# A change to a kernel

A Trainium2 kernel in Tile for eight cores. Each change is traced through the code before it is run; then its result is given, and at the end why.

## The inputs

From the reference program:

~~~python
D_MODEL = 1024
BATCH = 1
SEQ = 512
DEPTH = 2
HEAD_DIM = 64
GRID_W = 64
Q_BLOCK = 128
EPS = 1e-6
NEG_BIG = -1e30
F_MIN = 1e-6
A_HEADS = 6
A_KV_HEADS = 2
ROPE_THETA = 10000.0
B_HEADS = 4
B_KEY_DIM = 64
B_CHUNK = 64
C_HEADS = 6
C_KV_HEADS = 2
C_BRANCHES = ((128, 1), (512, 4), (2048, 16))
D_FF = 2816
CONV_W = 3
A_W = A_HEADS * HEAD_DIM
B_W = B_HEADS * HEAD_DIM
B_K = B_HEADS * B_KEY_DIM
C_W = C_HEADS * HEAD_DIM
MIX_W = A_W + B_W + C_W
SPLITS = (A_W, A_KV_HEADS * HEAD_DIM, A_KV_HEADS * HEAD_DIM,
          B_K, B_K, B_K, B_W, B_W,
          C_W, C_KV_HEADS * HEAD_DIM, C_KV_HEADS * HEAD_DIM)
IN_W = sum(SPLITS)
kernel_name = "hybrid_parallel_rope_hgrn2_dilated_encoder"
_drawn_inputs = setup_float32
def setup_float32(seed: int = 0) -> dict:
    key = jax.random.key(0)
    ks = jax.random.split(key, 20)
    nrm = lambda k, shape, s: jax.random.normal(k, shape, jnp.float32) * s
    return {
        "x": nrm(ks[0], (BATCH, SEQ, D_MODEL), 1.0),
        "c": nrm(ks[1], (BATCH, D_MODEL), 1.0),
        "w_ada": nrm(ks[2], (DEPTH, D_MODEL, 6 * D_MODEL), D_MODEL ** -0.5),
        "b_ada": nrm(ks[3], (DEPTH, 6 * D_MODEL), 0.01),
        "norm_g": 1.0 + nrm(ks[4], (DEPTH, 2, D_MODEL), 0.01),
        "w_in": nrm(ks[5], (DEPTH, D_MODEL, IN_W), D_MODEL ** -0.5),
        "a_q_norm": 1.0 + nrm(ks[6], (DEPTH, HEAD_DIM), 0.01),
        "a_k_norm": 1.0 + nrm(ks[7], (DEPTH, HEAD_DIM), 0.01),
        "b_lb": nrm(ks[8], (2, DEPTH, B_K), 0.5),
        "b_out_norm": 1.0 + nrm(ks[9], (DEPTH, HEAD_DIM), 0.01),
        "c_q_norm": 1.0 + nrm(ks[10], (DEPTH, HEAD_DIM), 0.01),
        "c_k_norm": 1.0 + nrm(ks[11], (DEPTH, HEAD_DIM), 0.01),
        "w_out": nrm(ks[12], (DEPTH, MIX_W, D_MODEL), MIX_W ** -0.5),
        "w_up": nrm(ks[13], (DEPTH, D_MODEL, 2 * D_FF), D_MODEL ** -0.5),
        "conv_w": nrm(ks[14], (DEPTH, CONV_W, 2 * D_FF), CONV_W ** -0.5),
        "conv_b": nrm(ks[15], (DEPTH, 2 * D_FF), 0.01),
        "w_down": nrm(ks[16], (DEPTH, D_FF, D_MODEL), D_FF ** -0.5),
    }
def setup_float32(seed=0):
    import zlib
    import numpy as np
    out = dict(_drawn_inputs(seed))
    spreads = {}
    factors = {'norm_g': 4.774,
     'a_q_norm': 8.0,
     'a_k_norm': 8.0,
     'b_out_norm': 8.0,
     'c_q_norm': 8.0,
     'c_k_norm': 8.0,
     'conv_b': 7.222}
    for name, (base, spread) in spreads.items():
        noise = np.random.default_rng([zlib.crc32(name.encode()), seed]).standard_normal(out[name].shape)
        drawn = base * np.exp(spread * noise) if base else spread * noise
        out[name] = __import__('jax').numpy.asarray(drawn.astype(out[name].dtype))
    for name, factor in factors.items():
        out[name] = (out[name] * factor).astype(out[name].dtype)
    return out
def setup_inputs():
    return {k: jnp.asarray(v).astype(jnp.bfloat16) for k, v in setup_float32(0).items()}
~~~

## The kernel

This version passes the check below. Parts that the changes do not touch are left out, as marked.

~~~python
# ... lines 1 to 6 stand in the diff
BF = mybir.dt.bfloat16
F32 = mybir.dt.float32
F16 = mybir.dt.float16
U8 = mybir.dt.uint8
ALL = [list(range(8))]
EPS = 1e-6
NEG = -1e30
FLOOR = float(np.log(1e-6) - np.log1p(-1e-6))
STRIP = 640
NSC = 9
def input_shard_spec():
    return {
        "w_ada": (None, None, ("core_a", "core_b", "hbm")),
        "b_ada": (None, ("core_a", "core_b", "hbm")),
    }
def _core_tables():
    inv = 10000.0 ** (-np.arange(0, 32, 2, dtype=np.float64) / 32)
    t = np.arange(512)
    def tab(ts):
        ar = (ts // 64)[:, None] * inv
        ac = (ts % 64)[:, None] * inv
        c = np.concatenate([np.cos(ar), np.cos(ar), np.cos(ac), np.cos(ac)], 1)
        s = np.concatenate([-np.sin(ar), np.sin(ar), -np.sin(ac), np.sin(ac)], 1)
        return c, s
    slopes = 2.0 ** (-8.0 * np.arange(1, 7) / 6)
    rope = np.zeros((8, 128, 2, 6, 64))
    strip = np.zeros((8, 128, 3, STRIP))
    sca = np.zeros((8, 128, NSC))
    for r in range(8):
        g, h = r // 2, r % 2
        tiles = [t[128 * k:128 * k + 128] for k in range(4)]
        tiles += [256 * h + 128 * j + np.arange(128) for j in range(2)]
        for b, ts in enumerate(tiles):
            if g < 2:
                c, s = tab(ts)
                rope[r, :, 0, b], rope[r, :, 1, b] = c, s
            else:
                rope[r, :, 0, b] = 1.0
        if g >= 2:
            d = np.abs(256 * h + np.arange(128)[:, None] - np.arange(STRIP)[None] + 128)
            cnt = (d <= 64) * 1.0 + ((d <= 256) & (d % 4 == 0)) + ((d <= 1024) & (d % 16 == 0))
            lc = np.where(cnt > 0, np.log(np.maximum(cnt, 1.0)), NEG)
            for e in range(3):
                strip[r, :, e] = np.maximum(lc - slopes[3 * (g - 2) + e] * d, NEG)
        sca[r, :, 0:7] = np.array([1.0 if g < 2 else 0.0, 0.0 if g < 2 else 1.0, 1.0 - h, float(h),
                                   -float(h), 1.0 - 2 * h, 2.0 * h - 1])[None]
        low = np.arange(128) < 64
        sca[r, :, 7] = np.where(low, -1.0, 1.0)
        sca[r, :, 8] = low
    per = np.concatenate([sca, rope.reshape(8, 128, 768)], 2)
    return per.astype(np.float32), strip.reshape(8, 128, 3 * STRIP).astype(np.float32)
def _masks():
    i = np.arange(128)
    s, t = i[:, None] % 64, np.arange(64)[None, :]
    out = np.zeros((2, 128, 4, 64), np.uint8)
    side = np.zeros((2, 128, 3, 256), np.float16)
    u = np.arange(256)
    for h in range(2):
        out[h, :, 0] = (s // 8 == t // 8) & ((s <= t) if h == 0 else (s >= t))
        for n, m in enumerate((8, 16, 32)):
            same = s // (2 * m) == t // (2 * m)
            sl, tl = s % (2 * m) < m, t % (2 * m) < m
            out[h, :, n + 1] = same & ((sl & ~tl) if h == 0 else (~sl & tl))
        for n, m in enumerate((64, 128)):
            side[h, :, n] = (u % (2 * m) < m) == (h == 0)
        side[h, :, 2] = ((i < 64) == (h == 0))[:, None]
    return out.reshape(2, 128, 256), side.reshape(2, 128, 768)
class _Tile:
    def __init__(self, make, prev, name):
        self.make, self.prev, self.name, self.t, self.acc = make, prev, name, None, []
    def __getitem__(self, k):
        if self.t is None:
            self.t = self.make()
        return self.t[k]
class _Op:
    __slots__ = ("engs", "cost", "fn", "deps", "succ", "dma", "cp", "left", "ready", "end", "inst", "n", "lat", "prio")
class _Plan:
    def __init__(self):
        self.ops, self.tags = [], {}
    def tile(self, pool, shape, dt, name, tag=None, n=1, **kw):
# ... lines 87 to 92 left out
        hist.append(t)
        return t
    def add(self, engs, cost, fn, r=(), w=(), after=(), dma=0.0, lat=0.0, prio=0.0):
        o = _Op()
        o.engs = engs if isinstance(engs, tuple) else (engs,)
        o.cost = cost if isinstance(cost, tuple) else (cost,) * len(o.engs)
        o.fn, o.dma, o.lat, o.n, o.succ, o.inst, o.prio = fn, dma, lat, len(self.ops), [], None, prio
        deps = set(a for a in after if a is not None)
        for keys, wr in ((r, False), (w, True)):
            for key in keys:
                t, sub = key if isinstance(key, tuple) else (key, None)
                for p, psub, pw in t.acc:
                    if (wr or pw) and (sub is None or psub is None or sub == psub):
                        deps.add(p)
                if t.prev is not None:
                    deps.update(p for p, _, _ in t.prev.acc)
        for keys, wr in ((r, False), (w, True)):
            for key in keys:
                t, sub = key if isinstance(key, tuple) else (key, None)
                t.acc.append((o, sub, wr))
        deps.discard(o)
        o.deps = list(deps)
        for d in deps:
            d.succ.append(o)
        self.ops.append(o)
        return o
    def run(self):
# ... lines 120 to 128 left out
        while avail:
# ... lines 130 to 153 left out
            for s in o.succ:
                s.left -= 1
                s.ready = max(s.ready, o.end + (0.13 if s.engs == (e,) else 0.2))
                if not s.left:
                    avail.append(s)
            order.append((st, len(order), o, e))
# ... lines 160 to 165 left out
def kernel(tc, ins, outs):
    nc = tc.nc
    out = outs[0]
    pid = nc.partition_id()
    g, h, mx, kv = pid // 2, pid % 2, pid // 4, (pid // 2) % 2
# ... lines 171 to 179 left out
    V, S, G, T = nc.vector, nc.scalar, nc.gpsimd, nc.tensor
    ET = mybir.EngineType
    P = _Plan()
    DA = ("DVE", "ACT")
    with tc.sbuf_pool(name="sb", bufs=1) as sb, tc.psum_pool(name="ps", bufs=1) as pp, \
            tc.tile_pool(name="dr", bufs=1, space=bass.MemoryType.DRAM) as dp:
        def st(shape, dt, name, tag=None, n=1):
            return P.tile(sb, shape, dt, name, tag, n)
        def bank(tag, shape, dt=F32, n=1):
# ... lines 189 to 192 left out
            class _View:
                def __getitem__(self, k):
                    v = t[:, 0:size]
                    if pat:
                        v = v.rearrange(pat, **dict(zip("bc", shape[2:])))
# ... lines 198 to 209 left out
        def copy(e, o, i):
            return V.tensor_copy(o, i) if e == "DVE" else S.activation(o, i, AF.Copy)
# ... lines 212 to 215 left out
        def warm(n, after, rhs=None, key=None, into=None):
            pz = into or ps("S", [128, 512])
# ... lines 218 to 221 left out
            return P.add("PE", 0.23 * n, go, r=[idh, key or side], w=[pz.key], after=after)
        def load(dst, src, w, dma, r=(), after=(), eng="SP", dyn=False, gate=(), chain=False, prio=0.0):
            if chain:
                queued = dma
                if window[0] > 50:
                    after = tuple(after) + tuple(bulk[-1:])
                for b_ in reversed(bulk):
                    if queued >= window[0]:
                        gate = tuple(gate) + (b_,)
                        break
                    queued += b_.dma
            def go(e):
                i = (nc.sync if e == "SP" else nc.scalar).dma_start(out=dst(), in_=src())
                for gt in gate:
                    if gt is not None:
                        tc.add_manual_dep(i.ins, gt.inst.ins.name,
                                          mybir.DependencyInfo(mybir.DependencyClass.Sync, mybir.DependencyReason.DATA),
                                          reason="load window")
                return i
            o = P.add(eng, 0.5 if dyn else 0.4, go, r=r, w=w, after=tuple(after) + tuple(gate) , dma=dma, prio=prio)
            if chain:
                bulk.append(o)
            return o
        def coll(sends, shared, r, w, dma, lat=0.0):
            def go(e):
                gr, sh = sends(), shared()
                with tc.collective(replica_groups=ALL, shared_outs=[t for ts in sh for t in ts], sems=len(gr)) as cc:
                    incs = []
                    for sem, bc in zip(cc.sems, gr):
                        inc = 0
                        for o, i, kw in bc:
                            inc += cc.remote_dma_broadcast_einops(o, i, remote_sem=sem, **kw)
                        incs.append(inc)
                    for sem, inc, ts in zip(cc.sems, incs, sh):
                        z = cc.wait_inc(sem, inc, acquire=ts)
                    return z
            return P.add("POOL", 0.1, go, r=r, w=w, dma=dma, lat=lat)
# ... lines 259 to 261 left out
        rank = iter(range(1000000, 0, -1000))
        early = lambda *a, **k: load(*a, prio=float(next(rank)), **k)
        wada, win, wout, wup, wdn = [None] * 2, [None] * 2, [None] * 2, [None] * 2, [None] * 2
        def load_ada(l, ks=range(4), gate=(), chain=False, ld=load, eng="SP"):
            if wada[l] is None:
                wada[l] = st([128, 8, 768], BF, f"wada{l}", "big")
            w = wada[l]
            for k in ks:
                ld(lambda k=k: w[:, 2 * k:2 * k + 2, :],
                   lambda k=k: ins["w_ada"][l].rearrange("(p a) n -> p a n", a=8)[:, 2 * k:2 * k + 2, :],
                   [(w, k)], 1.2, gate=gate, chain=chain, eng=eng)
        cT = st([128, 8], BF, "cT")
        early(lambda: cT[:], lambda: ins["c"][0, :].rearrange("(p a) -> p a", a=8), [cT], 0.06, eng="ACT")
        two = st([128, 2, 128], F32, "two")
        early(lambda: two[:].rearrange("p a b -> p (a b)"), lambda: two_d[:, :], [two], 0.36, eng="ACT")
        c2 = lambda: two[:, 0, :]
        idf = lambda: two[:, 1, :]
        xb = st([128, 512], BF, "xb")
        for s in range(2):
            early(lambda s=s: xb[64 * s:64 * s + 64, :],
                  lambda s=s: ins["x"][0].rearrange("(hh r) c -> hh r c", hh=2)[:, bass.ds(pid * 32, 32), 512 * s:512 * s + 512],
                  [(xb, s)], 0.2, dyn=True)
        vr = st([44, 128], BF, "vr")
        vs = st([4, 128], BF, "vs")
        P.add("DVE", 0.1, lambda e: V.memset(vs[:], 0.0), w=[vs], prio=2e6)
        early(lambda: vr[0:32, :], lambda: ins["norm_g"][:, :, :].rearrange("l i (a n) -> (l i a) n", n=128), [(vr, 1)], 0.05, eng="SP")
        early(lambda: vr[32:44, :], lambda: ins["b_ada"][:, :].rearrange("l (j n) -> (l j) n", n=128), [(vr, 2)], 0.05, eng="SP")
        load_ada(0, (0,), ld=early, eng="ACT")
        load_ada(0, (1, 2, 3), ld=early)
        per = st([128, NSC + 768], F32, "per")
        early(lambda: per[:], lambda: per_d[bass.ds(pid, 1), :, :].rearrange("o p n -> p (o n)"), [per], 1.2, dyn=True)
        gains = st([128, 2, 4, 64], BF, "gains")
        for n, k in enumerate(("a_q_norm", "a_k_norm", "c_q_norm", "c_k_norm")):
# ... lines 295 to 302 left out
        def load_win(l, gates, chain=False, js=(1, 2, 3, 4, 5, 0, 6), load=load):
            if win[l] is None:
                win[l] = st([128, 8, 640], BF, f"win{l}", "win")
            w = win[l]
            wr = ins["w_in"][l].rearrange("(a p) n -> p a n", p=128)
            for j in js:
                o, n, src, key = WIN[j]
                load(lambda o=o, n=n: w[:, :, o:o + n], lambda n=n, src=src: wr[:, :, bass.ds(src(), n)],
# ... lines 311 to 314 left out
        o64 = st([128, 128], BF, "o64")
        idh = st([128, 128], F16, "idh")
        idb = st([128, 128], BF, "idb")
# ... lines 318 to 331 left out
        P.add("DVE", 0.15, lambda e: V.tensor_copy(idh[:], idf()), r=[two], w=[idh])
        P.add("DVE", 0.15, lambda e: V.tensor_copy(idb[:], idf()), r=[two], w=[idb])
        X = st([128, 512], F32, "X")
        P.add("DVE", 0.3, lambda e: V.tensor_copy(X[:], xb[:]), r=[xb], w=[X])
        def rms_send(Gs, SH, gk, after=(), src=None):
            src = src or X
# ... lines 338 to 340 left out
            for c in range(2):
                cc = slice(256 * c, 256 * c + 256)
                P.add("ACT", 0.4, lambda e, c=c, cc=cc: S.activation(sq_[:], src[:, cc], AF.Square, accum_out=ss[:, 3 * c:3 * c + 1]),
                      r=[(src, c)], w=[sq_, (ss, 3 * c)], after=after)
# ... lines 345 to 349 left out
            pmo = P.add("PE", 0.4, pm_, r=[two, (ss, 0), (ss, 3)], w=[pm.key])
            P.add("ACT", 0.2, lambda e: S.activation(ss[:, 1:2], pm[:], AF.Ln, bias=eps[:, 0:1]), r=[pm.key, eps], w=[(ss, 1)])
            P.add("ACT", 0.2, lambda e: S.activation(ss[:, 2:3], ss[:, 1:2], AF.Exp, scale=-0.5), r=[(ss, 1)], w=[(ss, 2)])
            P.add("DVE", 0.25, lambda e: V.tensor_scalar(xn[:, 0:256], src[:, 0:256], ss[:, 2:3], None, op0=A.mult), r=[(src, 0), (ss, 2)], w=[(xn, 0)])
            P.add("ACT", 0.4, lambda e: S.activation(xn[:, 256:512], src[:, 256:512], AF.Copy, scale=ss[:, 2:3]), r=[(src, 1), (ss, 2)], w=[(xn, 1)])
            hs = st([128, 8, 2, 32], F16, "hs", n=2)
            for q in range(2):
# ... lines 357 to 360 left out
                tro = P.add("PE", 0.25, tr, r=[(xn, q), idh], w=[pt.key])
                eng = ("DVE", "ACT")[q]
                for s in range(2):
                    if Gs is None:
                        P.add(eng, 0.3, lambda e, s=s, q=q, pt=pt: copy(
                            e, hs[:, 4 * s + 2 * q:4 * s + 2 * q + 2].rearrange("p a h f -> p a (h f)"),
                            pt[:, :, 64 * s:64 * s + 64]), r=[pt.key], w=[(hs, (s, q))])
                    else:
                        for j in range(2):
# ... lines 370 to 376 left out
                            P.add(eng, 0.25, ev, r=[pt.key] + gk, w=[(hs, a)])
# ... lines 378 to 381 left out
        def gather(hs, name):
            hT = st([128, 8, 512], F16, name)
            def sends():
                hv = hT[:].rearrange("p a (h r f) -> p a h r f", h=2, r=8)
                return [[(hv[:, 4 * s:4 * s + 4, hh], hs[:, 4 * s:4 * s + 4, hh, :], dict(repeat="R p a f -> S p a R f"))
                         for hh in range(2)] for s in range(2)]
            o = tuple(p for p, _, w_ in hs.acc if w_)
            coll(sends, lambda: [[hT[:, 4 * s:4 * s + 4, :]] for s in range(2)], [hs], [hT], 2.9)
            return hT, o
        def first_exchange(hs, m0, mg):
            hT = st([128, 8, 512], F16, "hTa")
            def sends():
                hv = hT[:].rearrange("p a (h r f) -> p a h r f", h=2, r=8)
                x = [[(hv[:, :, hh], hs[:, :, hh, :], dict(repeat="R p a f -> S p a R f"))] for hh in range(2)]
                return [x[0], ada_send(m0, mg), x[1]]
            coll(sends, lambda: [[hT[:, :, 0:256]], [mg[:]], [hT[:, :, 256:512]]], [hs, m0], [hT, mg], 3.0)
# ... lines 398 to 403 left out
        hs0 = rms_send(None, None, [], src=xb)
        hs_done = P.ops[-1]
        vT = st([128, 48], F32, "vT")
        for k, (src, n, keys) in enumerate(((vr, 44, [(vr, 1), (vr, 2)]), (vs, 4, [vs]))):
            pv = ps("B", [128, 128], BF)
            P.add("PE", 0.2, lambda e, pv=pv, src=src, n=n: T.transpose(pv[:, 0:n], src[:], idb[0:n, 0:n]), r=keys + [idb], w=[pv.key])
            P.add("DVE", 0.2, lambda e, pv=pv, n=n, k=k: V.tensor_copy(vT[:, 44 * k:44 * k + n], pv[:, 0:n]), r=[pv.key], w=[(vT, k)])
# ... lines 411 to 427 left out
        def ada(l, after=()):
            pa = ps("OT"[l], [128, 6, 2])
            for k in range(4):
                def mm(e, k=k):
                    for a in (2 * k, 2 * k + 1):
                        for j in range(6):
                            i = T.matmul(pa[:, j, :], lhsT=wada[l][:, a, 128 * j:128 * j + 128], rhs=c16[:, a, :],
                                         start=(a == 0 and j == 0), stop=(a == 7 and j == 5))
                    return i
                P.add("PE", 0.65, mm, r=[(wada[l], k), c16], w=[pa.key], after=after)
# ... lines 438 to 440 left out
            def m_(e):
                V.tensor_tensor(m0[:, 0], pa[:, :, 0], vT[:, 32 + 6 * l:38 + 6 * l], op=A.add)
                return V.tensor_tensor(m0[:, 1], pa[:, :, 1], m0[:, 0], op=A.add)
            mo = P.add("DVE", 0.35, m_, r=[pa.key, (vT, 0)], w=[m0])
            return m0, mg, gs, mo
        def ada_send(m0, mg):
            return [(mg[:], m0[:, 1], dict(repeat="R p c -> S p R c"))]
# ... lines 448 to 450 left out
                P.add("DVE", 0.15, lambda e, i=i: V.scalar_tensor_tensor(
                    gs[:, i, :], m(8 + 24 * i, 16 + 24 * i), 1.0, vT[:, (2 * l + i) * 8:(2 * l + i) * 8 + 8],
                    op0=A.add, op1=A.mult), r=[mg, (vT, 0)], w=[(gs, i)])
            return m, gs, mg, mo
        def gate_rows(l, md):
# ... lines 456 to 460 left out
            P.add("PE", 0.3, lambda e: T.transpose(pg[0:48, :], m(0, 48), idf()), r=[mg, two], w=[pg.key])
            P.add("DVE", 0.2, lambda e: V.tensor_copy(mr[:], pg[0:48, :]), r=[pg.key], w=[mr])
            load(lambda: dr[:], lambda: mr[:], [drk], 0.1, r=[mr], after=bulk[-1:])
            gr = st([128, 2, 512], F16, f"gr{l}", "gr")
            for i in range(2):
                load(lambda i=i: gr[:, i, :],
# ... lines 467 to 476 left out
        load(lambda: masks[:].rearrange("p a b -> p (a b)"), lambda: mask_d[bass.ds(h, 1), :, :].rearrange("o p n -> p (o n)"),
             [masks], 0.1, dyn=True, gate=(hs_done,), after=(P.ops[-1],))
        side = st([128, 3, 256], F16, "side")
        load(lambda: side[:].rearrange("p a b -> p (a b)"), lambda: side_d[bass.ds(h, 1), :, :].rearrange("o p n -> p (o n)"),
             [side], 0.6, dyn=True, gate=(hs_done,), after=(P.ops[-1],))
        strip = st([128, 3, STRIP], F32, "strip")
        for e_ in range(3):
            load(lambda e_=e_: strip[:, e_, :], lambda e_=e_: strip_d[bass.ds(pid, 1), :, STRIP * e_:STRIP * e_ + STRIP].rearrange("o p n -> p (o n)"),
                 [(strip, e_)], 1.0, dyn=True, gate=(hs_done,), after=(P.ops[-1],), chain=True)
        cvr = st([16, 384], BF, "cvr")
        P.add("DVE", 0.1, lambda e: V.memset(cvr[:], 0.0), w=[cvr])
        for l in range(2):
            load(lambda l=l: cvr[6 * l:6 * l + 6, 0:352],
                 lambda l=l: ins["conv_w"][l].rearrange("k (b n) -> (k b) n", b=2)[:, bass.ds(pid * 352, 352)],
                 [(cvr, l)], 0.05, dyn=True, gate=(hs_done,), after=bulk[-1:])
        load(lambda: cvr[12:16, 0:352], lambda: ins["conv_b"][:, :].rearrange("l (b n) -> (l b) n", b=2)[:, bass.ds(pid * 352, 352)],
             [(cvr, 2)], 0.05, dyn=True, gate=(hs_done,), after=bulk[-1:])
# ... lines 494 to 503 left out
        def lower_bounds(after):
            P.add("DVE", 0.25, lb_a, r=[vT], w=[lbt], after=after)
            lbo.append(P.add("ACT", 0.2, lambda e: S.activation(lbt[:, 3:4], lbt[:, 2:3], AF.Exp), w=[lbt]))
# ... lines 507 to 517 left out
        def rope_gain(l, eng, after=()):
            E = {"DVE": V, "POOL": G}[eng]
            CG[l] = st([128, 10, 64], F32, f"CG{l}", "CG")
            SG[l] = st([128, 10, 64], F32, f"SG{l}", "SG")
            for qk in range(2):
# ... lines 523 to 535 left out
                P.add(eng, 0.5 if eng == "DVE" else 0.9, cg, r=[per, gq], w=[(CG[l], qk)], after=() if qk else after)
# ... lines 537 to 549 left out
                P.add(eng, 0.9 if eng == "DVE" else 2.0, sg, r=[per, gq], w=[(SG[l], qk)], after=() if qk else after)
        cvT = st([128, 3, 16], F32, "cvT")
        def conv_vectors():
            pc = ps("T", [128, 3, 16], BF)
# ... lines 554 to 557 left out
            P.add("PE", 0.3, pc_, r=[cvr, idb], w=[pc.key])
            P.add("DVE", 0.2, lambda e: V.tensor_copy(cvT[:], pc[:]), r=[pc.key], w=[cvT])
        def load_wout(l, gates):
            wout[l] = t = st([128, 8, 1024], BF, f"wout{l}", "big")
            w = ins["w_out"][l]
            res = []
            for i, r0 in ((0, 0), (2, 640)):
                v = w[r0:r0 + 384, :].rearrange("(g q) n -> q g n", g=2)
                res.append(load(lambda i=i: t[:, i:i + 2, :], lambda v=v: v[0:128], [(t, i)], 1.6, gate=gates, chain=True))
                res.append(load(lambda i=i: t[0:64, 4 + i:6 + i, :], lambda v=v: v[128:192], [(t, 4 + i)], 0.8, gate=gates, chain=True))
            res.append(load(lambda: t[64:128, 4:8, :], lambda: w[384:640, :].rearrange("(g q) n -> q g n", g=4), [(t, 9)], 1.6, gate=gates, chain=True))
            return res
        def load_wup(l, gates):
            wup[l] = t = st([128, 8, 704], BF, f"wup{l}", "wup")
            w = ins["w_up"][l].rearrange("(a p) n -> p a n", p=128)
            return [load(lambda b=b: t[:, :, 352 * b:352 * b + 352], lambda b=b: w[:, :, bass.ds(pid * 352 + 2816 * b, 352)],
                         [(t, b)], 2.2, dyn=True, gate=gates, chain=True) for b in range(2)]
        def load_wdn(l, pieces, gates):
            if wdn[l] is None:
                wdn[l] = st([128, 3, 8, 1024], BF, f"wdn{l}", "wdn")
# ... lines 578 to 580 left out
            for j in pieces:
                m, k = j // 4, j % 4
                n = 128 if m < 2 else 96
                res.append(load(lambda m=m, n=n, k=k: t[0:n, m, 2 * k:2 * k + 2, :],
# ... lines 585 to 589 left out
        def mixer(l, hT):
# ... lines 591 to 601 left out
            first = P.add("PE", 1.3, halves(pf, 448), r=[hT] + wkeys(l, 0), w=[pf.key])
            pk = [ps("S", [128, 2, 192]) for _ in range(2)]
            pqa = ps("O", [128, 2, 192])
            for tt in range(4):
# ... lines 606 to 610 left out
                P.add("PE", 0.9, rows, r=[hT] + wkeys(l, 1), w=[(pk[tt // 2].key, tt % 2)])
            for j in range(2):
# ... lines 613 to 617 left out
                P.add("PE", 0.9, rowq, r=[hT] + wkeys(l, 2), w=[(pqa.key, j)])
            P.add("PE", 1.3, halves(pq, 512), r=[hT] + wkeys(l, 4), w=[pq.key])
# ... lines 620 to 633 left out
                P.add("DVE", 0.2, lambda e: V.tensor_scalar(fm[:], xm[:], lbt[:, 1:2], lbt[:, 2:3], op0=A.mult, op1=A.max), r=[xm, lbt], w=[fm])
# ... lines 635 to 637 left out
            P.add(DA, (0.34, 0.3), lambda e: copy(e, q16[:], pq[:]), r=[pq.key], w=[q16])
            b = st([128, 256], F32, "bcum")
            P.add("DVE", 0.6, lambda e: V.tensor_tensor_scan(b[:], ones[:, 0:1].to_broadcast([128, 256]), lf[:], 0.0, op0=A.mult,
                                                             op1=A.subtract if l == 0 else A.add), r=[lf, ones], w=[b])
            Xs = st([128, 256], F32, "Xs")
            P.add("DVE", 0.4, lambda e: V.scalar_tensor_tensor(Xs[:], lf[:], sca(3 if l == 0 else 4), b[:], op0=A.mult, op1=A.add), r=[lf, b, per], w=[Xs])
# ... lines 644 to 652 left out
            for n in range(2):
                P.add(DA, (0.35, 0.4), lambda e, n=n: copy(e, VI[:, 2 * n:2 * n + 2, :], pk[n][:, :, 64:192]), r=[pk[n].key], w=[(VI, n)])
            es = []
            bt = st([128, 1], F32, "bt")
            P.add("DVE", 0.1, lambda e: V.tensor_scalar(bt[:], b[:, 255:256], sca(8), None, op0=A.mult), r=[b, per], w=[bt])
            for n in range(3):
# ... lines 659 to 673 left out
                P.add("DVE", 0.35, lambda e, ee=ee, qq=qq: V.tensor_tensor(qq[:], ee[:], q16[:].unsqueeze(1).to_broadcast([128, 2, 256]), op=A.mult),
                      r=[q16, ee], w=[qq])
# ... lines 676 to 683 left out
                es.append((qq, ee))
# ... lines 685 to 699 left out
            pgo = P.add("PE", 1.0, pg_, r=[hT] + wkeys(l, 3) + wkeys(l, 2), w=[pg.key])
# ... lines 701 to 708 left out
            P.add(("DVE", "POOL"), (0.35, 0.6), lambda e: TT(e).tensor_tensor(
                bs[HI, :, 64:96], gx[HI, :].rearrange("p (s f) -> p s f", f=32),
                gb[HI, :].rearrange("p (s f) -> p s f", f=32), op=A.mult), r=[gx, gb], w=[(bs, 1)])
            for grp in ((1, 2), (3, 0)):
                for k in range(2):
# ... lines 714 to 716 left out
                    def lev(e, grp=grp, k=k, pl=pl, lo_=lo_, hi_=hi_):
                        for x, n in enumerate(grp):
                            for blk in range(4):
# ... lines 720 to 725 left out
                                p0 = 64 * (blk % 2)
                                i = T.matmul(pl[p0:p0 + 64, x, blk // 2, :], lhsT=lhs, rhs=rhs, start=True, stop=True)
                        return i
                    P.add("PE", 0.5 if 0 not in grp else 0.9, lev, r=list(es[0]) if grp == (1, 2) else [em, ep] + list(es[1]), w=[pl.key])
                    for x, n in enumerate(grp):
# ... lines 731 to 735 left out
            for k in range(2):
# ... lines 737 to 742 left out
                P.add("PE", 0.25, s64, r=[qq1, kk1], w=[p64.key])
                P.add(DA, (0.34, 0.3), lambda e, k=k, p64=p64: copy(e, At[:, 2 * k:2 * k + 2, :], p64[:]), r=[p64.key], w=[(At, k)])
# ... lines 745 to 756 left out
            tko = P.add("PE", 0.4, tkk, r=[kk2, idh], w=[pkk.key])
            kkT = st([128, 2, 2, 128], F16, "kkT")
            P.add(DA, (0.34, 0.5), lambda e: copy(e, kkT[:], pkk[:]), r=[pkk.key], w=[kkT])
# ... lines 760 to 769 left out
            sto = P.add("PE", 0.6, states, r=[kkT, VI], w=[pS.key])
            for k in range(2):
                P.add(("ACT", "DVE")[k], (0.3, 0.27)[k], lambda e, k=k: copy(e, ST[64 * k:64 * k + 64, k], pS[64 * k:64 * k + 64]), r=[pS.key], w=[(ST, k)])
# ... lines 773 to 784 left out
            P.add("PE", 0.8, outs_, r=[VI, ST, qq2, At], w=[po.key])
# ... lines 786 to 793 left out
            for u, sl, n, qk_keys in ((0, slice(0, 4), 4, [(QK, 0), (QK, 1)]), (1, slice(4, 10), 6, [(QK, 2)])):
# ... lines 795 to 797 left out
                P.add("DVE", 0.8 * c, lambda e, sl=sl: V.tensor_tensor(T1[:, sl, :], QK[:, sl, :], CG[l][:, sl, :], op=A.mult),
                      r=qk_keys + [(CG[l], cgk)], w=[(T1, u)])
# ... lines 800 to 804 left out
                P.add("DVE", 0.75 * c, lambda e, sl=sl: V.tensor_reduce(s10[:, sl], sq[:, sl, :], axis=AX.X, op=A.add), r=[(sq, u)], w=[(s10, u)])
                P.add("ACT", 0.2, lambda e, sl=sl: S.activation(s10[:, sl], s10[:, sl], AF.Ln, scale=1.0 / 64.0, bias=eps[:, 0:1]), r=[eps], w=[(s10, u)])
                P.add("ACT", 0.2, lambda e, sl=sl: S.activation(s10[:, sl], s10[:, sl], AF.Exp, scale=-0.5), w=[(s10, u)])
                P.add("DVE", 0.75 * c, lambda e, sl=sl: V.tensor_tensor(T1[:, sl, :], T1[:, sl, :], T2[:, sl, :], op=A.add), r=[(T2, u)], w=[(T1, u)])
                P.add("DVE", 0.75 * c, lambda e, sl=sl, n=n: V.tensor_tensor(QN[:, sl, :], T1[:, sl, :], s10[:, sl].unsqueeze(2).to_broadcast([128, n, 64]), op=A.mult),
                      r=[(T1, u), (s10, u)], w=[(QN, u)])
# ... lines 811 to 815 left out
                P.add("PE", 0.11 * n, trn, r=[(QN, u), idh], w=[pT.key])
                dst = kT if u == 0 else qT
                P.add(DA, (0.08 * n, 0.12 * n), lambda e, u=u, pT=pT: copy(
# ... lines 819 to 823 left out
            for j in range(2):
                probs = []
                for e3 in range(3):
                    sc = ps("S", [128, 512])
# ... lines 828 to 830 left out
                    P.add("PE", 0.3, lambda e, j=j, e3=e3, sc=sc: T.matmul(sc[:], lhsT=qT[:, 3 * j + e3, :], rhs=kT[:], start=True, stop=True),
# ... lines 832 to 834 left out
                    smo = P.add("DVE", 0.63, lambda e, j=j, e3=e3, sc=sc, sm=sm, sv=sv: V.tensor_tensor_reduce(
                        sm[:], sc[:], strip[:, e3, 128 - 128 * j:640 - 128 * j], -1.0, 3e38, A.add, A.min, sv[:, 0:1]),
                        r=[sc.key, (strip, e3)], w=[sm, (sv, 0)])
# ... lines 838 to 840 left out
                    probs.append(pe)
                oXY = ps("OB"[j], [128, 256])
                den = ps("NS"[j], [128, 256])
                for e3, pe in enumerate(probs):
# ... lines 845 to 849 left out
                    P.add("PE", 0.43, tr4, r=[pe, idh], w=[pt.key])
                    PT = st([128, 4, 128], F16, "PT", n=3)
                    P.add(DA, (0.35, 0.5), lambda e, PT=PT, pt=pt: copy(e, PT[:].rearrange("p a b -> p (a b)"), pt[:].rearrange("p a b -> p (a b)")),
                          r=[pt.key], w=[PT])
                    def pvm(e, PT=PT, oXY=oXY, den=den, e3=e3):
                        p0, c0 = ((0, 0), (64, 0), (0, 128))[e3]
                        for t, lhs in ((oXY, lambda i: VI[:, i, 0:64]), (den, lambda i: on16[:])):
                            for i in range(4):
                                z = T.matmul(t[p0:p0 + 64, c0:c0 + 128], lhsT=lhs(i), rhs=PT[:, i, :], start=(i == 0), stop=(i == 3))
                        return z
                    last_pv = P.add("PE", 0.6, pvm, r=[PT, VI, on16], w=[(oXY.key, e3), (den.key, e3)])
# ... lines 861 to 868 left out
                P.add("DVE", 0.25, lambda e, j=j, oXY=oXY: V.tensor_tensor(xs[:, 4 * j:4 * j + 4, :].rearrange("p s f -> p (s f)"), oXY[:, 0:128], rd[:, j, 0:128], op=A.mult),
                      r=ok + [(rd, j)], w=[(xs, j)])
                P.add("DVE", 0.25, lambda e, j=j, oXY=oXY: V.tensor_tensor(ys[:, 4 * j:4 * j + 4, :].rearrange("p s f -> p (s f)"), oXY[0:64, 128:256], rd[0:64, j, 128:256], op=A.mult),
                      r=ok + [(rd, j)], w=[(ys, j)])
                ys0, yso = yso, P.ops[-1]
            br = st([128, 8, 96], F16, "br")
            bro = P.add("DVE", 0.6, lambda e: V.tensor_scalar(bs[HI, :, 0:64].rearrange("p s (h f) -> p h s f", h=2),
                                                              po[HI, :].rearrange("p (h s f) -> p h s f", h=2, s=8), 0.125, None, op0=A.mult),
                        r=[po.key], w=[(bs, 0)], after=(smo,))
            coll(lambda: [[(br[HI], bs[HI], dict(rearrange="R p S f -> S p R f"))]], lambda: [[br[HI]]], [bs], [br], 0.3, 2.0)
            XT = st([128, 8, 32], F16, "XT")
            YT = st([128, 8, 32], F16, "YT")
            coll(lambda: [[(XT[:], xs[:], dict(rearrange="R p S f -> S p R f"))], [(YT[0:64], ys[:], dict(rearrange="R p S f -> S p R f"))]],
                 lambda: [[XT[:]], [YT[0:64]]], [xs, ys], [XT, (YT, 0)], 0.3, 1.9)
            of = st([128, 4, 64], F32, "of")
            osq = st([128, 256], BF, "osq", "gx")
# ... lines 885 to 887 left out
            P.add("DVE", 0.35, lambda e: V.tensor_tensor(of[HI], bv(0), bv(1), op=A.add), r=[br], w=[of], after=(ys0,))
            P.add("DVE", 0.35, lambda e: V.tensor_tensor(osq[HI], fl(of), fl(of), op=A.mult), r=[of], w=[osq])
            pm = ps("B", [128, 256])
            ofo = P.add("PE", 0.25, lambda e: T.matmul(pm[:], lhsT=o64[HI, :], rhs=osq[HI, :], start=True, stop=True), r=[o64, osq], w=[pm.key])
            P.add("ACT", 0.3, lambda e: S.activation(rl[HI], pm[HI], AF.Ln, bias=eps[HI, 1:2]), r=[pm.key, eps], w=[rl], after=(lno,))
            P.add("ACT", 0.3, lambda e: S.activation(rl[HI], rl[HI], AF.Exp, scale=-0.5), w=[rl])
            P.add("DVE", 0.4, lambda e: V.scalar_tensor_tensor(fl(of), fl(of), vT[HI, 46 + l:47 + l], rl[HI], op0=A.mult, op1=A.mult),
                  r=[vT, rl], w=[of])
            P.add("DVE", 0.35, lambda e: V.tensor_tensor(YT[HI], of[HI].rearrange("p g (d f) -> p (g d) f", d=2), br[HI, :, 64:96], op=A.mult),
                  r=[of, br], w=[(YT, 1)])
            warm(2, (last_pv,))
            warm(WARM[0], (last_pv, ofo))
            pw = [ps(t, [128, 256]) for t in "ON"]
            for c in range(2):
                def proj(e, c=c):
                    for kt in range(8):
                        src = (XT if kt < 4 else YT)[:, 2 * (kt % 4):2 * (kt % 4) + 2, :].rearrange("p d f -> p (d f)")
                        for s in range(2):
                            i = T.matmul(pw[c][64 * s:64 * s + 64, :], lhsT=src, rhs=wout[l][:, kt, 512 * s + 256 * c:512 * s + 256 * c + 256],
                                         start=(kt == 0), stop=(kt == 7))
                    return i
                last_pj = P.add("PE", 1.0, proj, r=[XT, YT, wout[l]], w=[pw[c].key])
            warm(WARM[1], (last_pj,))
            return pw, first, yso, bro
        def resid(pw, gr, i):
            t = st([128, 512], F32, "rt", "yd")
            for c in range(2):
                cc = slice(256 * c, 256 * c + 256)
                P.add("DVE", 0.35, lambda e, c=c, cc=cc: V.tensor_tensor(t[:, cc], pw[c][:], gr[:, i, cc], op=A.mult),
                      r=[pw[c].key, (gr, (i, 0)), (gr, (i, 1))], w=[(t, c)], after=(P.ops[-1],) if c else ())
                P.add("DVE", 0.35, lambda e, cc=cc: V.tensor_tensor(X[:, cc], t[:, cc], X[:, cc], op=A.add), r=[(t, c)], w=[(X, c)])
        def ffn(l, hT, before, loads):
            FT = []
            pre = P.add("ACT", 1.28, lambda e: S.preload_act_table_set("silu_and_others"), after=before)
            cv = lambda m, kind, b, n: (lambda c: cvT[0:n, m, c:c + 1])(6 * l + kind * 2 + b if kind < 3 else 12 + 2 * l + b)
            last = None
            pus = [ps("BS"[b], [128, 512]) for _ in range(3) for b in range(2)]
            for i_, s in ((0, 0), (1, 0), (2, 0), (0, 1), (1, 1), (2, 1), (3, 0), (3, 1), (4, 0), (4, 1), (5, 0), (5, 1)):
                m, b = i_ // 2, i_ % 2
                n = 128 if m < 2 else 96
                def up(e, m=m, n=n, b=b, s=s, pu=pus[i_]):
                    for a in range(4 * s, 4 * s + 4):
                        i = T.matmul(pu[0:n, :], lhsT=wup[l][:, a, 352 * b + 128 * m:352 * b + 128 * m + n], rhs=hT[:, a, :],
                                     start=(a == 0), stop=(a == 7))
                    return i
                P.add("PE", 1.0, up, r=[hT, (wup[l], b)], w=[pus[i_].key], prio=1e5 - 1e3 * len(P.ops) / 100)
            for m in range(3):
                n = 128 if m < 2 else 96
                cs_ = []
                for b in range(2):
                    pu = pus[2 * m + b]
                    c1 = st([128, 512], F32, "c1", ("t0", "t1", "t2", "sm_0")[(2 * m + b) % 4])
                    P.add("ACT", 0.65, lambda e, m=m, b=b, n=n, c1=c1, pu=pu: S.activation(
                        c1[0:n, :], pu[0:n, :], AF.Identity, scale=cv(m, 1, b, n), bias=cv(m, 3, b, n)), r=[pu.key, cvT], w=[c1])
                    def taps(e, m=m, b=b, n=n, c1=c1, pu=pu):
                        V.scalar_tensor_tensor(c1[0:n, 1:512], pu[0:n, 0:511], cv(m, 0, b, n), c1[0:n, 1:512], op0=A.mult, op1=A.add)
                        return V.scalar_tensor_tensor(c1[0:n, 0:511], pu[0:n, 1:512], cv(m, 2, b, n), c1[0:n, 0:511], op0=A.mult, op1=A.add)
                    P.add("DVE", 1.25, taps, r=[pu.key, cvT], w=[c1])
                    cs_.append(c1)
                sl = st([128, 512], F16, "sl", n=1)
                P.add("ACT", 0.5, lambda e, n=n, sl=sl, c=cs_[0]: S.activation(sl[0:n, :], c[0:n, :], AF.Silu), r=[cs_[0]], w=[sl], after=(pre,))
                ac = st([128, 512], F16, "ac", f"qq{m}")
                last = P.ops[-1]
                P.add("DVE", 0.6, lambda e, n=n, sl=sl, c=cs_[1], ac=ac: V.tensor_tensor(ac[0:n, :], c[0:n, :], sl[0:n, :], op=A.mult),
                             r=[cs_[1], sl], w=[ac])
                ft = st([128, 8, 64], F16, "ft", f"e{m}")
                fc = P.ops[-1]
                coll(lambda n=n, ft=ft, ac=ac: [[(ft[0:n].rearrange("p r (h f) -> p r h f", h=2),
                                                  ac[0:n].rearrange("p (h s f) -> p h s f", h=2, s=8),
                                                  dict(rearrange="R p h S f -> S p R h f"))]],
                     lambda n=n, ft=ft: [[ft[0:n]]], [ac], [ft], 0.36)
                FT.append(ft)
                if l == 0:
                    loads[m](fc)
            post = P.add("ACT", 1.28, lambda e: S.preload_act_table_set("natural_log_exp_and_others"), after=(last,))
            pd = [ps(t, [128, 256]) for t in "ON"]
            for m in range(3):
                n = 128 if m < 2 else 96
                for c in range(2):
                    def down(e, m=m, n=n, c=c):
                        for r in range(8):
                            for s in range(2):
                                o = 512 * s + 256 * c
                                i = T.matmul(pd[c][64 * s:64 * s + 64, :], lhsT=FT[m][0:n, r, :], rhs=wdn[l][0:n, m, r, o:o + 256],
                                             start=(m == 0 and r == 0), stop=(m == 2 and r == 7))
                        return i
                    dn = P.add("PE", 0.95, down, r=[FT[m]] + [(wdn[l], (m, k)) for k in range(4)], w=[pd[c].key])
                if m == 0 and l == 0:
                    a1 = ada(1, (dn,))
                    coll(lambda: [ada_send(a1[0], a1[1])], lambda: [[a1[1][:]]], [a1[0]], [a1[1]], 0.1)
                    mods[1] = ada_vec(1, *a1)
            return pd, post
        def layer(l, table=()):
            m, gs, mg, mo = mods[l]
            if l == 0:
                h1 = st([128, 8, 512], F16, "hTb")
                for a in range(8):
                    def md(e, a=a):
                        if e == "ACT":
                            return S.activation(h1[:, a, :], xg0[:, a, :], AF.Identity, scale=gs[:, 0, a:a + 1], bias=m(a, a + 1))
                        return V.tensor_scalar(h1[:, a, :], xg0[:, a, :], gs[:, 0, a:a + 1], m(a, a + 1), op0=A.mult, op1=A.add)
                    mdo = P.add(DA, (0.33, 0.72), md, r=[xg0, (gs, 0), mg], w=[(h1, a)])
                rope_gain(0, "DVE", (mdo,))
            else:
                hs1 = rms_send(lambda a: gs[:, 0, a:a + 1], lambda a: m(a, a + 1), [(gs, 0), mg], table)
                h1, g1 = gather(hs1, "hTb")
            gg = g1 if l else ()
            if l:
                load_wout(l, gg)
            window[0] = 2.5 if l else 100.0
            if not l:
                load_wout(l, gg)
            if not l:
                gr = gate_rows(l, mods[l])
            load_wup(l, gg)
            if l:
                gr = gate_rows(l, mods[l])
            load_wdn(l, range(1) if l == 0 else range(4), gg)
            window[0] = 2.5
            pw, first, xa, bro = mixer(l, h1)
            if l == 0:
                load_wdn(0, (1,), (bro,))
            load_wdn(l, range(2, 6) if l == 0 else range(4, 8), (xa,))
            if l == 0:
                lower_bounds((first,))
            resid(pw, gr, 0)
            hs2 = rms_send(lambda a: gs[:, 1, a:a + 1], lambda a: m(24 + a, 25 + a), [(gs, 1), mg])
            before = tuple(P.ops[-8:]) + ((lbo[0],) if l == 0 else ())
            if l == 0:
                conv_vectors()
            h2, g2 = gather(hs2, "hTa")
            load_wdn(l, range(8, 12) if l else range(6, 9), g2)
            if l == 0:
                load_ada(1, gate=g2, chain=True)
                rope_gain(1, "POOL")
            pd, post = ffn(l, h2, before, (
                lambda o: load_wdn(0, (9, 10), (o,)),
                lambda o: load_wdn(0, (11,), (o,)),
                lambda o: load_win(1, (o,), chain=True)))
# ... lines 1027 to 1045 stand in the diff
~~~

## The check

Each version is built for the chip and then run in the instruction-level simulator with its race detector on. The run must end, and the outputs must be finite and agree with the reference within bounds. A version can fail by a data race, a semaphore race, a deadlock, NaN or inf, wrong values, a read of memory that it has not written, or a refusal by the build. The simulator fills memory that was never written with NaN and refuses most reads of bytes that still belong to an earlier tile. Tile gives a tile its slot at its first write; tiles of one tag take their slots in the order in which the code first writes them, while other ready work may be reordered; a deadlock over slots is found when the kernel is built. The race detector takes semaphore waits and drains, with what follows from them, as order. Queue order serves between TensorE's matmuls and transposes, except in the row-tile case below; on another engine it does not order a compute instruction's write after an earlier compute instruction's read, whatever the distance. It also counts as data races, when nothing orders them, two engines on one PSUM bank and 32-partition quadrant, reads included; two matmuls from different row tiles of one tiling mode into one bank and quadrant; and two Pool instructions in which different Q7 cores both read or both write the same 16 partitions, the cores being counted from each operand's start partition. A wait on an engine's compute instruction covers its earlier compute instructions. Most reads of SBUF or PSUM bytes last written under another tensor's name are refused, padding included.

## Change 1, to the kernel above

~~~diff
--- before.py
+++ after.py
@@ -1,6 +1,7 @@
 import numpy as np
 import concourse.bass as bass
 from concourse import mybir
+from concourse.libnrt import PhysicalAddress, get_dma_mask_from_physical, logical_to_physical_core_id
 A = mybir.AluOpType
 AF = mybir.ActivationFunctionType
 AX = mybir.AxisListType
@@ -1027,19 +1028,34 @@
             resid(pd, gr, 1)
             return (post,)
         layer(1, layer(0))
-        xo = st([128, 512], BF, "xo", "xb")
         fo = st([128, 8, 512], BF, "fo", "hTb")
         cols = [slice(256 * k, 256 * k + 256) for k in range(2)]
         for k, c in enumerate(cols):
-            P.add(("DVE", "ACT"), (0.2, 0.35), lambda e, c=c: copy(e, xo[:, c], X[:, c]), r=[(X, k)], w=[(xo, k)])
-        coll(lambda: [[(fo[:, :, c], xo[:, c], dict(repeat="R p f -> S p R f"))] for c in cols],
-             lambda: [[fo[:, :, c]] for c in cols], [xo], [fo], 3.0)
+            P.add(("DVE", "ACT"), (0.2, 0.35), lambda e, c=c: copy(e, fo[:, 0, c], X[:, c]), r=[(X, k)], w=[(fo, k)])
+        with tc.manual_schedule(engines={ET.PE, ET.Activation, ET.DVE, ET.SP}):
+            P.run()
+        with tc.collective(replica_groups=ALL, shared_outs=[fo[:, 1:8, c] for c in cols], sems=2) as cc:
+            for arm in tc.SwitchCoreId([ET.Pool], n=128):
+                rank = arm.logical % 8
+                incs = []
+                for r in range(8):
+                    peer = logical_to_physical_core_id(arm.logical - rank + r, arm.node_id_4)
+                    to = logical_to_physical_core_id(arm.logical - rank, arm.node_id_4)
+                    mask = get_dma_mask_from_physical(peer, to)
+                    incs.append(bin(mask).count("1"))
+                    if r == rank and rank:
+                        pa = PhysicalAddress.from_phys(to, node_id=arm.node_id_4)
+                        for k, c in enumerate(cols):
+                            cc.remote_dma(fo[:, rank, c], fo[:, 0, c], remote_sem=cc.sems[k], pid=pa.pnc, routing_id=pa.rid,
+                                          dma_engine_mask=mask)
+                if rank == 0:
+                    cc.wait_entry_barrier(synchronizes=[fo[:, 1:8, c] for c in cols])
+                    for k, c in enumerate(cols):
+                        cc.wait_inc(cc.sems[k], sum(incs[1:]), acquire=[fo[:, 1:8, c]])
         for k, c in enumerate(cols):
             for s in range(2):
                 for hh in range(2):
                     p0 = 64 * s + 32 * hh
-                    eng = "SP" if s == 0 else "ACT"
-                    load(lambda s=s, hh=hh, k=k: out[0, 256 * hh:256 * hh + 256, 512 * s + 256 * k:512 * s + 256 * k + 256].rearrange("(r f) c -> f r c", r=8),
-                         lambda p0=p0, c=c: fo[p0:p0 + 32, :, c], [], 0.4, r=[(fo, k)], eng=eng)
-        with tc.manual_schedule(engines={ET.PE, ET.Activation, ET.DVE, ET.SP}):
-            P.run()
+                    (nc.sync if s == 0 else nc.scalar).dma_start(
+                        out=out[0, 256 * hh:256 * hh + 256, 512 * s + 256 * k:512 * s + 256 * k + 256].rearrange("(r f) c -> f r c", r=8),
+                        in_=fo[p0:p0 + 32, :, c])
~~~

### Trace

1. The diff, in order.
 (a) The import block gains `PhysicalAddress`, `get_dma_mask_from_physical` and `logical_to_physical_core_id`.
 (b) The tile `xo` (tag "xb") goes. The X-to-bf16 copies now write `fo[:, 0, c]`, with `fo` of shape [128, 8, 512] BF, tag "hTb".
 (c) The broadcast `coll` that filled `fo[:, :, c]` on every core goes.
 (d) `P.run()` moves ahead of the final exchange.
 (e) A hand-written `tc.collective` with two semaphores and a `SwitchCoreId` on Pool sends to rank 0 only.
 (f) The eight output loads become direct `dma_start` calls on SP and ACT, placed after the collective.

2. Copies, hunk (b). For k=0, c is 0:256; for k=1, c is 256:512. `copy(e, fo[:, 0, c], X[:, c])` reads [128, 256] F32 in SBUF and writes [128, 256] BF in SBUF, on DVE by `tensor_copy` or on ACT by `activation` Copy. Both engines may read and write SBUF and convert the type. The keys `w=[(fo, k)]` are disjoint for the two halves, and `r=[(X, k)]` follows the second `resid` of the last layer. Is the slot free at that first write? `add` puts in `t.prev.acc`, which covers every plan access to layer 1's `h1`, and Tile holds the slot until its release. This closes.

3. Space. `fo` was already [128, 8, 512] BF, 8 × 512 × 2 = 8192 bytes a partition, equal to the F16 `h1` of the same tag. `xo` is removed. No growth.

4. Plan order, hunk (d). `P.run()` now emits both copies and ends the `manual_schedule` block before the collective is written. Does moving it lose an order? The removed `coll` carried `r=[xo], w=[fo]`, and the removed loads carried `r=[(fo, k)]`. The new code is outside the plan, so its order comes from Tile's own tracking of accesses to the real tile behind `fo`: the sends name `fo[:, 0, c]`, written by DVE or ACT, and the output DMAs name `fo[p0:p0 + 32, :, c]`. Tile makes semaphores for RAW and WAW, so the dropped keys are covered for local accesses.

5. The sends, by hand. In the arm with rank 0: r runs 0 to 7, `incs` gains eight popcounts, the test `r == rank and rank` is false at r=0 because rank is 0, so no send. The arm then does `wait_entry_barrier` and, for k=0 and k=1, waits on `cc.sems[k]` for `sum(incs[1:])`, the seven popcounts of peers 1 to 7.
 Rank 3: at r=3 it computes `peer` as its own physical core and `to` as rank 0's, and issues two `remote_dma`: `fo[:, 3, c]` at rank 0 from its local `fo[:, 0, c]`, one for each semaphore.
 Rank 7: likewise into `fo[:, 7, c]`.
 Rank 0 gets slots 1 to 7, one sender each, all disjoint, and holds its own rows in slot 0.

6. Can the waits be met by wrong increments or be too large? Each sender uses the mask that rank 0 computes with the same `peer` and `to`, since `arm.logical - rank` is the same base for all eight. The count on `cc.sems[0]` comes from k=0 sends only, and `cc.sems[1]` from k=1 only. No send is counted twice. That the increment equals the popcount rests on builder behaviour that is not printed; the formula is at least consistent on both sides.

7. Could a sender overwrite rank 0's `h1` before rank 0 has finished with it? `shared_outs` names `fo[:, 1:8, c]`, and a collective has ready signals for which its peers wait; rank 0, which sends nothing, takes the entry barrier explicitly with `synchronizes=` on the same ranges. The inner details are left out, but nothing printed shows a missing order. No deadlock shows either: ranks 1 to 7 wait for nothing from rank 0 beyond readiness.

8. Rank 0's output. `fo[p0:p0 + 32, :, c]` is [32, 8, 256]; the destination is `out[0, 256*hh:..., ...]` viewed as `f r c` with r=8, so 32 × 8 × 256. Slot r holds core r's 32 rows for each hh, with partition 64s + 32hh + f, as in the load of `xb`. All eight slots are written on rank 0, with `acquire` before the read. Rank 0 is right. The DMA steps partitions in dim 0 only, and a plain bf16 copy may go from SP or ACT.

9. The same output loop on ranks 1 to 7. It stands outside the `for arm` loop and outside `if rank == 0`, so every core runs all eight `dma_start` calls, and each reads all eight slots. Who writes `fo[:, 1:8, c]` on rank 3? The plan writes only slot 0. The arm's `remote_dma` has as destination `fo[:, 3, c]` at `pid=pa.pnc`, where `pa` is built from `to`, rank 0. No core sends to rank 3, because every sender has the same `to`. The `acquire=[fo[:, 1:8, c]]` is in the rank 0 branch. The removed `coll` had `dict(repeat="R p f -> S p R f")`, which filled all slots on every core; nothing takes its place.

10. What do those bytes hold on rank 3? The tag "hTb" slot was last filled by layer 1's `gather(hs1, "hTb")`, whose `hT` is [128, 8, 512] F16 and covers all 8192 bytes. `fo[:, 1:8, :]` is bytes 1024 to 8191 of each partition, still last written under `h1`'s name. The first DMA, k=0, s=0, hh=0, reads partitions 0 to 31 at slots 0 to 7, columns 0:256: slot 0 is fresh, slots 1 to 7 are the old tile. Does naming the range in `shared_outs` count as a write here? It is a declaration; no data reaches this core, and most reads of SBUF or PSUM bytes last written under another tensor's name are refused, with nothing to exempt this DMA's read. If it were let through, rank 3's `out` would hold fp16 bits of h1 taken as bf16 in seven of every eight 32-row groups.

11. Weighing. The exchange on rank 0 is consistent in slots, shapes and counts. The read in steps 9 and 10 is made on seven cores on every schedule, before any comparison of values. The doubt left is whether only core 0's output matters and whether the declared range is treated as written; wrong values on the other cores would come only after that. The forecast is a refused read of stale slots of `fo` on a core other than rank 0.

Verdict before the run: it reads memory that it has not written, or goes out of bounds (chance of passing: 27 in 100).

### Result

The version read memory that it had not written, or went out of bounds.

~~~text
concourse.bass_interp.WorkerFailure: Worker process crashed during simulation: 3 (exit code 1), 4 (exit code 1), 7 (exit code 1)
Worker 3 raised RuntimeError: Attempt to read data for sbuf tensor fo_2_2150 (id: 249) accessed memory that's potentially conflicting with
- hTb_1_1314 (line 93, id: 153)
(The other workers' errors are in this exception's `raised`, and on stderr.)
~~~

## Trying a fix

Steps 9 and 10 found it: workers 3, 4 and 7 are receivers of nothing, and worker 3's output loads read `fo_2_2150` (id 249) where bytes of `hTb_1_1314` (id 153) remain. Only core 0 owns eight filled slots, so only it may run these loads.

~~~diff
--- before.py
+++ after.py
@@ -1053,9 +1053,10 @@
                     for k, c in enumerate(cols):
                         cc.wait_inc(cc.sems[k], sum(incs[1:]), acquire=[fo[:, 1:8, c]])
-        for k, c in enumerate(cols):
-            for s in range(2):
-                for hh in range(2):
-                    p0 = 64 * s + 32 * hh
-                    (nc.sync if s == 0 else nc.scalar).dma_start(
-                        out=out[0, 256 * hh:256 * hh + 256, 512 * s + 256 * k:512 * s + 256 * k + 256].rearrange("(r f) c -> f r c", r=8),
-                        in_=fo[p0:p0 + 32, :, c])
+        with tc.If(pid < 1):
+            for k, c in enumerate(cols):
+                for s in range(2):
+                    for hh in range(2):
+                        p0 = 64 * s + 32 * hh
+                        (nc.sync if s == 0 else nc.scalar).dma_start(
+                            out=out[0, 256 * hh:256 * hh + 256, 512 * s + 256 * k:512 * s + 256 * k + 256].rearrange("(r f) c -> f r c", r=8),
+                            in_=fo[p0:p0 + 32, :, c])
~~~

With `tc.If(pid < 1)` cores 1 to 7 issue no output load, so the stale slots are never read. Core 0 reads after the join and waits for the largest announced count on each semaphore. Space and counts stay as they were. The risks are that the check wants `out` from every core, that the conditional needs a form of `pid` the build refuses, and that the hand-written sends hide a race the crash masked. Chance of passing: 62 in 100.

The patched version passed the check.

The run confirms that no core now reads a stale slot and that the check accepts cores 1 to 7 storing nothing to `out`; the patched version was not run on a chip. The patch cures the fault and gives up no part of the change. The loads could also go in the rank 0 arm, if the switch covered SP and Activation as well as Pool; no run tested that.

## Why change 1 failed

The rule is the check's: most reads of SBUF or PSUM bytes last written under another tensor's name are refused, the output loads' reads of `fo` here included. It is applied on each core to the writes that land in that core's memory. Before the change, the removed `coll` with `dict(repeat="R p f -> S p R f")` filled every slot of `fo` on every core, so loads run by all cores were safe.

On a chip the stale read raises nothing by the printed code: rank 0's rows are complete, and the other seven cores store old `h1` bytes as bf16 in slots 1 to 7 of their `out`.

The trace in hindsight. The forecast was right; steps 9 and 10 decided it. One step is false in a detail that the verdict does not rest on: step 5 has rank 0's arm wait on `cc.sems[k]`, but `cc.wait_inc` as called here only announces the count and holds no engine; it is rank 0's later reads and writes of `fo[:, 1:8, c]` that wait for it.

The failing run settles step 10's question: naming the range in `shared_outs` does not count as a write. The patched version settles step 11's doubt about the other cores' `out`: the check accepts that cores 1 to 7 store nothing there. Step 6's increment per popcount and step 7's readiness signals rested on builder behaviour not printed; the patched version keeps both unchanged and passes. Step 11's order, refusal before any comparison, agrees with the message.

To carry over. When an all-core broadcast becomes a send to one core, check whether the reads after the join still run on every core, and for each core who writes each slice under the new tile's name.
